# A change to a kernel

A Trainium2 kernel in Tile. Each change is traced through the code before it is run; then its result is given, and at the end why.

## The inputs

From the reference program:

~~~python
D_MODEL = 1024
BATCH = 1
SEQ = 512
DEPTH = 1
CTX_LEN = 256
GRID_W = 64
EPS = 1e-6
HG_HEADS = 4
HG_DK = 128
HG_DV = 128
HG_KDIM = HG_HEADS * HG_DK
HG_WIDTH = HG_HEADS * HG_DV
CHUNK = 32
HY_WIDTH = 512
HY_SHORT = 3
HY_EMB = 33
HY_FILTER_HIDDEN = 64
HY_FILTER_SCALE = 0.05
HY_DECAY_TARGET = 1e-2
HY_FAST_PCT = 0.3
HY_SLOW_PCT = 1.5
SPLIT_POINTS = (HG_KDIM, 2 * HG_KDIM, 3 * HG_KDIM, 3 * HG_KDIM + HG_WIDTH,
                3 * HG_KDIM + 2 * HG_WIDTH, 3 * HG_KDIM + 2 * HG_WIDTH + 3 * HY_WIDTH)
IN_WIDTH = 3 * HG_KDIM + 2 * HG_WIDTH + 3 * HY_WIDTH + 2 * D_MODEL
N_GROUPS = 4
EXPERTS_PER_GROUP = 8
TOP_K = 2
D_EXPERT = 512
kernel_name = "hybrid_hgrn2_hyena_hmoe_dit_block"
F32 = jnp.float32
~~~

The reference program's inputs, by name, type and shape:

~~~text
x: float32 [1, 512, 1024]
c: float32 [1, 1024]
ctx: float32 [1, 256, 1024]
c_ctx: float32 [1024]
ada_w: float32 [1, 1024, 6144]
ada_b: float32 [1, 6144]
norm1_g: float32 [1, 1024]
norm2_g: float32 [1, 1024]
w_in: float32 [1, 1024, 6144]
hgrn_lb: float32 [2, 2, 512]
hgrn_norm_g: float32 [1, 128]
hy_conv_w: float32 [1, 3, 1536]
hy_conv_b: float32 [1, 1536]
hy_filt_w1: float32 [1, 33, 64]
hy_filt_b1: float32 [1, 64]
hy_filt_freq1: float32 [1, 64]
hy_filt_w2: float32 [1, 64, 64]
hy_filt_b2: float32 [1, 64]
hy_filt_freq2: float32 [1, 64]
hy_filt_w3: float32 [1, 64, 1024]
hy_d: float32 [1, 512]
w_proj_a: float32 [1, 512, 1024]
w_proj_b: float32 [1, 512, 1024]
w_out: float32 [1, 1024, 1024]
moe_router_g_w: float32 [1, 1024, 4]
moe_router_g_b: float32 [1, 4]
moe_router_e_w: float32 [1, 4, 1024, 8]
moe_router_e_b: float32 [1, 4, 8]
moe_w_gate: float32 [1, 4, 8, 1024, 512]
moe_w_up: float32 [1, 4, 8, 1024, 512]
moe_w_down: float32 [1, 4, 8, 512, 1024]
final_norm_g: float32 [1024]
~~~

## The kernel

This version passes the check below. Parts that the changes do not touch are left out, as marked.

~~~python
import math
from contextlib import ExitStack
import concourse.bass as bass
import concourse.tile as tile
from concourse import mybir
from concourse.bass import ds
from concourse._compat import with_exitstack
F32 = mybir.dt.float32
F32R = mybir.dt.float32r
BF = mybir.dt.bfloat16
I32 = mybir.dt.int32
AF = mybir.ActivationFunctionType
OP = mybir.AluOpType
AX = mybir.AxisListType
P = 128
T = 512
NT = 4
TC = 256
D = 1024
KD = 8
H = 4
EPS = 1e-6
NE = 32
CAP = 64
NEXTRA = 15
NA = 19
NB = 23
NJ = 14
NU = 3
N8 = 10
FIX = 4
# ... lines 32 to 34 left out
PRIO = 150
LEAD = 2
BIG = 16
LAG = 4
NV = 5
TWO_PI_HI = 6.28125
TWO_PI_LO = 2.0 * math.pi - 6.28125
MAGIC = 12582912.0
C_ID, C_MF, C_MD, C_ONE, C_TRI, C_TOK, C_I8, C_I32, C_HALF, C_N = 0, 128, 256, 288, 416, 544, 548, 556, 588, 590
@with_exitstack
def kernel_body(ctx: ExitStack, tc: tile.TileContext, a, out, dbg=None):
    nc = tc.nc
    V, G = nc.vector, nc.gpsimd
    dbg = dbg or {}
    PSUM = bass.MemoryType.PSUM
    NOSYNC = mybir.DependencyInfo(mybir.DependencyClass.NoSync, mybir.DependencyReason.DATA)
    def dump(name, tile_ap, idx=None):
        if name in dbg:
            dst = dbg[name] if idx is None else dbg[name][idx]
            nc.sync.dma_start(dst, tile_ap)
    const = ctx.enter_context(tc.tile_pool(name="const", bufs=1))
    dram = ctx.enter_context(tc.tile_pool(name="dram", bufs=1, space=bass.MemoryType.DRAM))
    pp = ctx.enter_context(tc.tile_pool(name="pp", bufs=1, space=PSUM))
    base = ctx.enter_context(tc.tile_pool(name="base", bufs=1))
    mid = ctx.enter_context(tc.tile_pool(name="mid", bufs=1))
    front = ExitStack()
    fp = front.enter_context(tc.tile_pool(name="front", bufs=1))
    def ps_mm(shape=(P, 512)):
        return pp.tile(list(shape), F32, name="ps_mm", tag="mm", bufs=4)
    def ps_t(shape=(P, 512)):
        return pp.tile(list(shape), F32, name="ps_t", tag="t", bufs=4)
    def th(name, shape=(P, 512), dt=F32):
        return fp.tile(list(shape), dt, name=name, tag="h", bufs=NB)
    def tj(name, shape=(P, 512), dt=F32):
        return fp.tile(list(shape), dt, name=name, tag="j", bufs=NJ)
    def ts(name, shape=(P, 512), dt=F32):
        return fp.tile(list(shape), dt, name=name, tag="s", bufs=3)
    def ta(name, shape=(P, 2, 512), dt=F32):
        return mid.tile(list(shape), dt, name=name, tag="a", bufs=NA)
    def unit(name, shape, dt=F32):
        return base.tile(list(shape), dt, name=name, tag="w8", bufs=NU)
    gate, users = [None], []
    def act(o, i, f, **kw):
        r = nc.scalar.activation(o, i, f, **kw)
        if f not in (AF.Copy, AF.Identity, AF.Square):
            users.append(r)
            if gate[0] is not None:
                tc.add_manual_dep(r.ins, gate[0].ins.name, NOSYNC, reason="activation table")
        return r
    def act_set(name):
        p = nc.scalar.preload_act_table_set(name)
        for r in users:
            tc.add_manual_dep(p.ins, r.ins.name, NOSYNC, reason="activation table")
        users.clear()
        gate[0] = p
    EXPLN, SIGM, SILU = "natural_log_exp_and_others", "sigmoid_and_others", "silu_and_others"
    def mm(o, l, r, start=True, stop=True):
        nc.tensor.matmul(o, l, r, start=start, stop=stop)
    def mm3(o, l, r, start, stop):
        mm(o, l[1], r[0], start, False)
        mm(o, l[0], r[1], False, False)
        mm(o, l[0], r[0], False, stop)
    def split(view, shape):
        hi = fp.tile(list(shape), F32R, name="wh", tag="wh", bufs=2)
        lo = fp.tile(list(shape), F32R, name="wl", tag="wl", bufs=2)
        act(hi, view, AF.Copy)
        V.tensor_sub(lo, view, hi)
        return hi, lo
    def later(r):
        return tc.keep_in_program_order(r)
    cst = const.tile([P, C_N], F32, name="cst")
# ... lines 106 to 110 left out
    cT = const.tile([P, 2, KD], F32, name="cT")
# ... lines 112 to 120 left out
    eps_t = const.tile([P, 1], F32, name="eps_t")
# ... lines 122 to 138 left out
    zero = const.tile([P, 512], BF, name="zero")
    V.memset(zero, 0.0)
    def warm(n):
        p = ps_t()
        for i in range(n):
            mm(p, zero[:, 0:P], zero)
    V.tensor_copy(fw[0:33, 0, 64:P], fw[0:33, 0, 0:64])
    V.tensor_copy(fw[0:64, 1, 64:P], fw[0:64, 1, 0:64])
    pf = const.tile([P, 4], F32, name="pf")
    prm = const.tile([P, P], F32, name="prm")
    def cw(w, n):
        return prm[:, w * 12 + n:w * 12 + n + 1]
    def cb(n):
        return prm[:, 36 + n:37 + n]
    def hyd(n):
        return prm[:, 48 + n:49 + n]
    ng = prm[:, 68:69]
    xs_d = dram.tile([T, D], F32, name="xs_d")
    mrow_d = dram.tile([4, D], F32, name="mrow_d")
    ada_v = a["ada_w"][0].rearrange("(p k) n -> p k n", k=KD)
    w_in_v = a["w_in"][0].rearrange("(k p) n -> p k n", p=P)
    def columns2(c0, c1):
        w = unit("wi", (P, 2, KD, P))
        nc.sync.dma_start(w[:, 0], w_in_v[:, :, c0:c0 + P])
        nc.sync.dma_start(w[:, 1], w_in_v[:, :, c1:c1 + P])
        return w[:, 0], w[:, 1]
    def columns(c0):
        w = unit("wi", (P, KD, 256))
        nc.sync.dma_start(w, w_in_v[:, :, c0:c0 + 256])
        return w[:, :, 0:P], w[:, :, P:2 * P]
    xts = []
# ... lines 170 to 188 left out
    def ada_row(k):
        for j in range(4):
            mm(pada[32 * j:32 * j + 32], ccs[:, k, :], aws[k][:, j * 512:(j + 1) * 512], k == 0, k == KD - 1)
# ... lines 192 to 200 left out
    ccs = const.tile([P, KD, 32], F32, name="ccs")
# ... lines 202 to 205 left out
    def sin_layer(ps, b, f, nm):
        x = tj(nm + "a")
        V.tensor_scalar(x, ps, pf[:, b:b + 1], pf[:, f:f + 1], op0=OP.add, op1=OP.mult)
        n = tj(nm + "n")
        V.tensor_scalar(n, x, 1.0 / (2.0 * math.pi), MAGIC, op0=OP.mult, op1=OP.add)
        V.tensor_scalar(n, n, MAGIC, None, op0=OP.subtract)
        V.scalar_tensor_tensor(x, n, -TWO_PI_HI, x, op0=OP.mult, op1=OP.add)
        V.scalar_tensor_tensor(x, n, -TWO_PI_LO, x, op0=OP.mult, op1=OP.add)
        V.tensor_scalar(x, x, 3.1415925, -3.1415925, op0=OP.min, op1=OP.max)
        s = tj(nm + "s")
        act(s, x, AF.Sin)
        return s
# ... lines 218 to 228 left out
    def rstd_of(x, nm, junk, n=D):
        ss = const.tile([P, 1], F32, name=nm + "s", tag="st", bufs=8)
        act(junk, x, AF.Square, accum_out=ss)
        act(ss, ss, AF.Ln, scale=1.0 / n, bias=eps_t)
        r = const.tile([P, 1], F32, name=nm + "r", tag="st", bufs=8)
        act(r, ss, AF.Exp, scale=-0.5)
        return r
    hp, hm, xn = [], [], []
    def filters(m):
        for j, (dst, nm) in enumerate(((hp, "hp"), (hm, "hm"))):
            ph = ps_t()
            mm(ph, h2f[:, m * P:(m + 1) * P], w3[:, j])
            x = tj(f"{nm}{m}")
            V.tensor_mul(x, ph, dec[m])
            dst.append(x)
    def normed(i):
        r = rstd_of(xts[i], "x", th("junk", (P, D), BF))
        xn.append(ta("xn", (P, D)))
        V.tensor_scalar(xn[i], xts[i], r, None, op0=OP.mult)
    def dft_steps(b, srcs_c, srcs_s, new, r, hold=False):
        for cs, src in ((0, srcs_c), (2, srcs_s)):
            p2 = []
            for par in range(2):
# ... lines 252 to 255 left out
                if par == 0:
                    yield
            if hold and cs:
                yield
            o = th("dto")
            act(o, p2[1], AF.Copy)
# ... lines 262 to 267 left out
            r += [x, y]
            yield
    def dft(b, srcs_c, srcs_s, new):
        r = []
        for _ in dft_steps(b, srcs_c, srcs_s, new, r):
            pass
        return r
    def new_a():
        t = ta("spec")
        return t[:, 0], t[:, 1]
# ... lines 278 to 305 left out
    VLO = (0, 2, 4, 6)
    def turned(k, pool):
        p = pool()
        for i in range(NT):
            nc.tensor.transpose(p[:, i * P:(i + 1) * P], xn[i][:, k * P:(k + 1) * P], ident)
        return p
# ... lines 312 to 320 left out
    gc = const.tile([P, 2, KD], F32, name="gc")
    sc = const.tile([P, 2, KD], F32, name="sc")
    def by_k(x):
        return x.rearrange("p (j k) -> p k j", k=4)
    def shift_scale(j):
        V.tensor_add(by_k(sc[:, j]), pc[:, :, 0, :, j], by_k(prm[:, 81:89]))
        V.tensor_add(by_k(gc[:, j]), pc[:, :, 1, :, j], by_k(prm[:, 89:97]))
        V.scalar_tensor_tensor(gc[:, j], gc[:, j], 1.0, prm[:, 73:81], op0=OP.add, op1=OP.mult)
# ... lines 329 to 332 left out
    ws = [[fp.tile([P, KD, P], F32R, name=n, tag=n, bufs=2) for n in ("wh", "wl")] for w in firsts]
    pair = [ps_mm() for w in ws]
    def high(j):
        act(ws[j][0], firsts[j], AF.Copy)
    def low(j, eng):
        eng.tensor_sub(ws[j][1], firsts[j], ws[j][0])
    def partial(j, k):
        hi, lo = ws[j]
        mm3(pair[j], (hi[:, k], lo[:, k]), (hT[k][:, 0], hT[k][:, 1]), k == 0, k == KD - 1)
    raw = []
    def ready(k):
        if k + 5 < KD:
            pre.append(turned(k + 5, (ps_t, ps_mm, ps_t)[k]))
        raw.append(ts("hraw"))
        g, s = gc[:, 0, k:k + 1], sc[:, 0, k:k + 1]
        V.tensor_scalar(raw[k], pre[k], g, s, op0=OP.mult, op1=OP.add)
        hT.append(ta("hT", dt=F32R))
        act(hT[k][:, 0], pre[k], AF.Identity, scale=g, bias=s)
    def rest(k):
        (V if k in VLO else G).tensor_sub(hT[k][:, 1], raw[k], hT[k][:, 0])
# ... lines 353 to 372 left out
    def parts_of(w):
        return split(w, (P, KD, P))
    def times_x(w):
        p = ps_mm()
        for k in range(KD):
            mm3(p, (w[0][:, k], w[1][:, k]), (hT[k][:, 0], hT[k][:, 1]), k == 0, k == KD - 1)
        return p
    def times_ctx(w):
        q = ps_mm((P, TC))
        for k in range(KD):
            mm3(q, (w[0][:, k], w[1][:, k]), (hcT[k // 2][:, k % 2, 0], hcT[k // 2][:, k % 2, 1]), k == 0, k == KD - 1)
        return q
    def proj(w):
        return times_x(parts_of(w))
    def conv3(u, p, n):
        act(u, p, AF.Identity, scale=cw(1, n), bias=cb(n))
        V.scalar_tensor_tensor(u[:, 1:T], p[:, 0:T - 1], cw(0, n), u[:, 1:T], op0=OP.mult, op1=OP.add)
        V.scalar_tensor_tensor(u[:, 0:T - 1], p[:, 1:T], cw(2, n), u[:, 0:T - 1], op0=OP.mult, op1=OP.add)
    hcT = []
    def norm_ctx():
        cts = []
        for i in range(2):
# ... lines 395 to 398 left out
            cts.append(x)
        yield
        for kk in range(KD // 2):
            p = ps_t((P, 2, TC))
# ... lines 403 to 413 left out
            hcT.append(t)
            yield
    def weights():
        for j in range(1, 4):
            yield from columns2(2560 + P * j, 3072 + P * j)
        for j in range(0, 4, 2):
            yield from columns(3584 + P * j)
        yield from columns2(512, 1024)
    ut2 = [ta("u") for j in range(2)]
    u = [ut2[j // 2][:, j % 2] for j in range(4)]
# ... lines 424 to 426 left out
    def evac(n, p):
        if n < 8:
            j = n // 2
            if n % 2 == 0:
                conv3(u[j], p, j)
            else:
                x1 = tj("x1")
                conv3(x1, p, 4 + j)
                G.tensor_mul(u[j], u[j], x1)
        else:
            conv3(x0[n - 8], p, n)
# ... lines 438 to 442 left out
    def advance(n):
        nonlocal last
        p = times_x(seq.pop(0))
        seq.append(parts_of(next(wsrc)))
        evac(n - 1, last)
        last = p
# ... lines 449 to 467 left out
    Y = []
    def product(b, r):
# ... lines 470 to 472 left out
        for re, s, kr, ks in ((re0, s0, kr0, ks0), (re1, s1, kr1, ks1)):
# ... lines 474 to 481 left out
            pr.append((yr, re))
            yield
        (yr0, ys0), (yr1, ys1) = pr
        A, B, C, Dd = (th(f"Y{n}{b}") for n in range(4))
# ... lines 486 to 489 left out
        Y.append((A, B, C, Dd))
        yield
    def new_j():
        return tj("dx"), tj("dy")
# ... lines 494 to 514 left out
    Z, ZC, VB, VC, Q, S = {}, {}, {}, {}, {}, {}
    def gate_of(h, d, w):
        p, q = times_x(w), times_ctx(w)
        if d == 0:
            ZC[h] = tj("zc", (P, 2, TC))
        Z[d, h] = tj("z")
        act(Z[d, h], p, AF.Copy)
        V.tensor_copy(ZC[h][:, d], q)
# ... lines 523 to 544 left out
    lbc = const.tile([P, 3, 8], F32, name="lbc")
    mx = const.tile([P, 8], F32, name="lbm")
    V.tensor_max(mx, prm[:, 52:60], prm[:, 60:68])
    e01 = const.tile([P, 2, 8], F32, name="lbe")
# ... lines 549 to 555 left out
    def lb(d, h):
        return lbc[:, 0, d * 4 + h:d * 4 + h + 1]
    def oml(d, h):
        return lbc[:, 1, d * 4 + h:d * 4 + h + 1]
    smask = fp.tile([P, T + 32], F32, name="smask")
# ... lines 561 to 602 left out
    at = fp.tile([P, 4, P], F32, name="at")
    atd = fp.tile([P, 4, 32], F32, name="atd")
# ... lines 605 to 618 left out
        act(r, r, AF.Exp)
        V.scalar_tensor_tensor(r, ZC[h][:, d], oml(d, h), r, op0=OP.mult, op1=OP.mult)
        p = ps_t((P, TC))
        for b in range(2):
            nc.tensor.transpose(p[:, b * P:(b + 1) * P], r[:, b * P:(b + 1) * P], ident)
        kt = th("ckt", (P, TC))
        act(kt, p, AF.Copy)
        s = S2[h][:, d]
        S[d, h] = s
        p = ps_t((P, P))
        for b in range(2):
            mm(p, kt[:, b * P:(b + 1) * P], VC[h][:, b], b == 0, b == 1)
        V.tensor_copy(s[:, 0 if d == 0 else 3, :], p)
    def r4(x):
        return x.rearrange("p (b l c) -> p b l c", l=4, c=32)
    def r16(x):
        return x.rearrange("p (j c) -> p j c", c=32)
    def gla(d, h, lf):
        kk, q = Z[d, h], Q[h]
        c = th("c")
        if d == 0:
            V.tensor_tensor_scan(c, smask[:, 0:T], lf, 0.0, op0=OP.mult, op1=OP.add)
            mid, end = 16, 31
        else:
            V.tensor_tensor_scan(c[:, ::-1], smask[:, 1:T + 1][:, ::-1], lf[:, ::-1], 0.0, op0=OP.mult, op1=OP.add)
            mid, end = 15, 0
        c16 = r16(c)
        Qp = th("Qp")
        V.tensor_sub(r16(Qp), c16, c16[:, :, mid:mid + 1].to_broadcast([P, 16, 32]))
        Ke = th("Ke")
        V.tensor_sub(r16(Ke), c16[:, :, end:end + 1].to_broadcast([P, 16, 32]), c16)
        E = const.tile([P, 4, 4], F32, name="E", tag="E", bufs=2)
        act(E, c[:, end::32].rearrange("p (b l) -> p b l", l=4), AF.Exp)
        Kp = th("Kp")
        act(Kp, Qp, AF.Exp, scale=-1.0)
        act(Qp, Qp, AF.Exp)
        act(Ke, Ke, AF.Exp)
        Qe = c
        act(Qe, c, AF.Exp)
        V.tensor_mul(Qp, Qp, q)
        V.scalar_tensor_tensor(Kp, kk, oml(d, h), Kp, op0=OP.mult, op1=OP.mult)
        V.tensor_mul(Qe, Qe, q)
        V.scalar_tensor_tensor(Ke, kk, oml(d, h), Ke, op0=OP.mult, op1=OP.mult)
        F = const.tile([P, 4, 16], F32, name="F", tag="F", bufs=2)
        G.memset(F, 1.0)
        G.tensor_copy(F[:, :, 1], E[:, :, 0])
        G.tensor_mul(F[:, :, 2], E[:, :, 0], E[:, :, 1])
        G.tensor_mul(F[:, :, 3], F[:, :, 2], E[:, :, 2])
        G.tensor_copy(F[:, :, 6], E[:, :, 3])
        G.tensor_mul(F[:, :, 5], E[:, :, 2], E[:, :, 3])
        G.tensor_mul(F[:, :, 4], F[:, :, 5], E[:, :, 1])
        G.tensor_mul(F[:, :, 8], F[:, :, 2], F[:, :, 5])
        e1, e2 = E[:, :, 1], E[:, :, 2]
        if d == 0:
            G.tensor_copy(F[:, :, 10], e1)
            G.tensor_mul(F[:, :, 11], e1, e2)
            G.tensor_copy(F[:, :, 13], e2)
            up, dn = F[:, :, 0:4], F[:, :, 4:8]
        else:
            G.tensor_mul(F[:, :, 9], e1, e2)
            G.tensor_copy(F[:, :, 10], e2)
            G.tensor_copy(F[:, :, 12], e1)
            up, dn = F[:, :, 4:8], F[:, :, 0:4]
        fa, fb = F[:, :, 9:12], F[:, :, 12:14]
        KU = th("KU")
        G.tensor_mul(r4(KU), r4(Ke), dn[:, :, :, None].to_broadcast([P, 4, 4, 32]))
        Za = th("Za")[:, 0:384].rearrange("p (b l c) -> p b l c", l=3, c=32)
        sa = slice(1, 4) if d == 0 else slice(0, 3)
        G.tensor_mul(Za, r4(Qe)[:, :, sa], fa[:, :, :, None].to_broadcast([P, 4, 3, 32]))
        Zb = th("Zb")[:, 0:256].rearrange("p (b l c) -> p b l c", l=2, c=32)
        sb = slice(2, 4) if d == 0 else slice(0, 2)
        G.tensor_mul(Zb, r4(Qe)[:, :, sb], fb[:, :, :, None].to_broadcast([P, 4, 2, 32]))
        Zi = th("Zi")
        G.tensor_mul(r4(Zi), r4(Qe), up[:, :, :, None].to_broadcast([P, 4, 4, 32]))
        bs = (0, 1, 2) if d == 0 else (3, 2, 1)
        pk = ps_t((P, 3, P))
        for n, b in enumerate(bs):
            nc.tensor.transpose(pk[:, n], KU[:, b * P:(b + 1) * P], ident)
        kut = th("kut")[:, 0:384].rearrange("p (b c) -> p b c", c=P)
        act(kut, pk, AF.Copy)
        pu = ps_t((P, 3, P))
        for n, b in enumerate(bs):
            mm(pu[:, n], kut[:, n], VB[h][:, b])
        s = S[d, h]
        for n, b in enumerate(bs):
            nb = b + 1 if d == 0 else b - 1
            V.scalar_tensor_tensor(s[:, nb], s[:, b], F[:, b, 8:9], pu[:, n], op0=OP.mult, op1=OP.add)
        ps = ps_t((P, 4, P))
        for b in range(4):
            for i in range(4):
                k = slice(b * P + 32 * i, b * P + 32 * i + 32)
                o = ps[32 * i:32 * i + 32, b]
                if d == 0:
                    mm(o[:, 32 * i:32 * i + 32], Kp[:, k], Qp[:, k])
                    if i == 0:
                        mm(o[:, 32:128], Ke[:, k], Za[:, b])
                    elif i == 1:
                        mm(o[:, 64:128], Ke[:, k], Zb[:, b])
                    elif i == 2:
                        mm(o[:, 96:128], Ke[:, k], Qe[:, b * P + 96:b * P + 128])
                else:
                    mm(o[:, 96:128], Kp[:, k], Qp[:, k])
                    if i == 3:
                        mm(o[:, 0:96], Ke[:, k], Za[:, b])
                    elif i == 2:
                        mm(o[:, 0:64], Ke[:, k], Zb[:, b])
                    elif i == 1:
                        mm(o[:, 0:32], Ke[:, k], Qe[:, b * P:b * P + 32])
        if d == 1:
            V.tensor_mul(atd, ps[:, :, 96:128], maskd[:, None, :].to_broadcast([P, 4, 32]))
        for i in range(4):
            pr = slice(32 * i, 32 * i + 32)
            if d == 0:
                V.tensor_mul(at[pr, :, 32 * i:], ps[pr, :, 32 * i:],
                             maskf[pr, 32 * i:][:, None, :].to_broadcast([32, 4, P - 32 * i]))
            else:
                if i > 0:
                    V.tensor_copy(at[pr, :, 0:32 * i], ps[pr, :, 0:32 * i])
                x = at[pr, :, 32 * i:32 * i + 32]
                V.tensor_add(x, x, atd[pr])
        return Zi
    def core(h, sgc, sg):
        for d in range(2):
            ctx_state(d, h, sgc[:, d])
        zf = gla(0, h, sg[0])
        zb = gla(1, h, sg[1])
        po = ps_t()
        for b in range(4):
            o = po[:, b * P:(b + 1) * P]
            v = VB[h][:, b]
            mm(o, v, at[:, b], True, False)
            mm(o, S[0, h][:, b], zf[:, b * P:(b + 1) * P], False, False)
            mm(o, S[1, h][:, b], zb[:, b * P:(b + 1) * P], False, True)
        ot = th("ot")
        V.tensor_scalar(ot, po, ng, None, op0=OP.mult)
        sq = th("sq")
        act(sq, po, AF.Square)
        pm = ps_t()
        mm(pm, ones_m, sq)
        V.tensor_copy(sq, pm)
        return ot, sq
    def readout(ot, sq):
        act(sq, sq, AF.Ln, bias=eps_t)
        act(sq, sq, AF.Exp, scale=-0.5)
        V.tensor_mul(ot, ot, sq)
        return ot
    O = {}
    late = None
    proj_head(0)
    for h in range(4):
        r = sig_head(h)
        if late is not None:
            O[h - 1] = readout(*late)
        late = core(h, *r)
        if h < 3:
            proj_head(h + 1)
    wp_v = [a[n][0].rearrange("(k p) n -> p k n", p=P) for n in ("w_proj_a", "w_proj_b")]
    def branch_cols(j, c0):
        w = unit("wp", (P, 4, 512))
        nc.sync.dma_start(w, wp_v[j][:, :, c0:c0 + 512])
        return [w[:, :, i * P:(i + 1) * P] for i in range(4)]
    def times_y(w, y):
        p = ps_mm()
        for k in range(4):
            mm3(p, (w[0][:, k], w[1][:, k]), y[k], k == 0, k == 3)
        return p
    ada = dict(n=0)
    def ada_step():
        half, k = divmod(ada["n"], KD)
        ada["n"] += 1
        c0 = 2048 + 2048 * half
        if k == 0:
            ada["acc"] = [th("acc") for j in range(4)]
        for j in range(4):
            w, acc = th("ada"), ada["acc"][j]
            nc.sync.dma_start(w, ada_v[:, k, c0 + j * 512:c0 + (j + 1) * 512])
            if k == 0:
                V.tensor_scalar(acc, w, ccs[:, k, 0:1], None, op0=OP.mult)
            else:
                V.scalar_tensor_tensor(acc, w, ccs[:, k, 0:1], acc, op0=OP.mult, op1=OP.add)
    def ada_end():
        if ada["n"] % KD or "acc" not in ada:
            return
        acc, half = ada.pop("acc"), ada["n"] // KD - 1
        c0 = 2048 + 2048 * half
        brow = th("brow")
        G.memset(brow, 0.0)
        nc.scalar.dma_start(brow[0:128:32], a["ada_b"][0, c0:c0 + 2048].rearrange("(j n) -> j n", n=512))
        p = ps_t()
        for j in range(4):
            mm(p[32 * j:32 * j + 32], ones_m[:, 0:32], acc[j])
        mr = th("mr")
        V.scalar_tensor_tensor(mr, p, float(P), brow, op0=OP.mult, op1=OP.add)
        nc.scalar.dma_start(mrow_d.rearrange("m (j n) -> (m j) n", n=512)[4 * half:4 * half + 4], mr[0:128:32])
    gr = []
    for c in range(2):
        for w in columns(2048 + 256 * c):
            x = tj("g")
            act(x, proj(w), AF.Copy)
            gr.append(x)
            ada_step()
    def gates():
        for j, c0 in ((1, 5120), (0, 4096)):
            for n in range(8):
                if n % 2 == 0:
                    wg = columns(c0 + n * P)
                if n % 4 == 0:
                    wb = branch_cols(j, n * P)
                yield split(wg[n % 2], (P, KD, P))
                yield split(wb[n % 4], (P, 4, P))
    O[3] = readout(*late)
    act_set(SIGM)
    order.enter_context(tc.manual_schedule(engines={mybir.EngineType.PE, mybir.EngineType.DVE}))
    gsrc = gates()
    seq = [next(gsrc), next(gsrc)]
    def advance(f, y=None):
        p = f(seq.pop(0)) if y is None else f(seq.pop(0), y)
        seq.extend(w for w in [next(gsrc, None)] if w is not None)
        return p
    ya, gb = [], []
    for n in range(8):
        x, e = tj("gb"), tj("gs")
        act(e, advance(times_x), AF.Sigmoid)
        ada_end()
        p = advance(times_y, yb)
        V.tensor_mul(x, p, e)
        gb.append(x)
        ada_step()
        if n < 4:
            s = th("sgg")
            act(s, gr[n], AF.Sigmoid)
            G.tensor_mul(s, s, gr[n])
            V.tensor_mul(s, s, O[n])
            dump("y_a", s, n)
            hl = ta("ya", dt=F32R)
            act(hl[:, 0], s, AF.Copy)
            G.tensor_sub(hl[:, 1], s, hl[:, 0])
            ya.append((hl[:, 0], hl[:, 1]))
    w_out_v = a["w_out"][0].rearrange("(k p) d -> p k d", p=P)
    def out_raw(kk, hf):
        w = unit("wo", (P, 4, 512))
        nc.sync.dma_start(w, w_out_v[:, 4 * kk:4 * kk + 4, hf * 512:(hf + 1) * 512])
        return w
    def halves(hi, lo, w):
        act(hi, w, AF.Copy)
        V.tensor_sub(lo, w, hi)
        return hi, lo
    def row(m, tile_):
        nc.gpsimd.dma_start(tile_, mrow_d[m:m + 1, :].to_broadcast([P, D]))
    mix, wo0, es = [], [], []
    def mixed(n):
        hl = ta("mix", dt=F32R)
        act(hl[:, 0], es[n], AF.Copy)
        V.tensor_sub(hl[:, 1], es[n], hl[:, 0])
        mix.append((hl[:, 0], hl[:, 1]))
    for n in range(8):
        e = tj("ga")
        act(e, advance(times_x), AF.Sigmoid)
        ada_end()
        p = advance(times_y, ya)
        V.tensor_mul(e, e, p)
        G.tensor_add(e, e, gb[n])
        dump("mixed", e, n)
        es.append(e)
        if n < 4:
            ada_step()
        if n > 0:
            mixed(n - 1)
        if n in (3, 5):
            w = out_raw(n // 4, 0)
            for k in range(4):
                wo0.append(halves(th("woh", dt=F32R), th("wol", dt=F32R), w[:, k]))
    mixed(7)
    order.close()
    act_set(EXPLN)
    xacc = []
    for i in range(NT):
        x = ta("xacc", (P, D))
        nc.scalar.dma_start(x, xs_d[i * P:(i + 1) * P, :])
        xacc.append(x)
    gt1 = fp.tile([P, D], F32, name="gt1", tag="wh", bufs=2)
    row(0, gt1)
    raw1 = [out_raw(kk, 1) for kk in range(2)]
    wr = ts("wr", (P, KD, 36))
    later(nc.scalar.dma_start(wr[:, :, 0:4], a["moe_router_g_w"][0].rearrange("(k p) g -> p k g", p=P)))
    for g in range(4):
        later(nc.scalar.dma_start(wr[:, :, 4 + 8 * g:12 + 8 * g], a["moe_router_e_w"][0, g].rearrange("(k p) e -> p k e", p=P)))
    c0 = const.tile([P, 36], F32, name="c0")
    later(nc.scalar.dma_start(c0[:, 0:4], a["moe_router_g_b"].to_broadcast([P, 4])))
    later(nc.scalar.dma_start(c0[:, 4:36], a["moe_router_e_b"].rearrange("o g e -> o (g e)").to_broadcast([P, 32])))
    L = const.tile([P, NT, 36], F32, name="L")
    ss = const.tile([P, 2, NT], F32, name="ss")
    def add_x(i, hf, p):
        xs = xacc[i][:, hf * 512:(hf + 1) * 512]
        V.tensor_add(xs, xs, p)
        act(p, xs, AF.Square, accum_out=ss[:, hf, i:i + 1])
    def out_proj(i, hf, wo):
        p = ps_mm()
        for n in range(KD):
            k = (n + 6 * hf) % KD
            mm3(p, tuple(m[:, i * P:(i + 1) * P] for m in mix[k]), wo[k], n == 0, n == KD - 1)
            if n < KD - 1:
                yield
        if hf == 0:
            t = tj("wt")
            V.tensor_mul(t, p, gt1[:, 0:512])
            p = t
        xs = xacc[i][:, hf * 512:(hf + 1) * 512]
        V.tensor_add(xs, xs, p)
        act(p, xs, AF.Square, accum_out=ss[:, hf, i:i + 1])
        yield
    def steps(g, n=KD):
        for i in range(n):
            next(g)
    def router(i, hf):
        p = ps_t((P, 4, P))
        for j in range(4):
            nc.tensor.transpose(p[:, j], xacc[i][:, hf * 512 + j * P:hf * 512 + (j + 1) * P], ident)
        xT = ts("xT", (P, 4, P))
        if i % 2:
            V.tensor_copy(xT, p)
        else:
            act(xT, p, AF.Copy)
        p = ps_t((P, 36))
        for j in range(4):
            mm(p, xT[:, j], wr[:, 4 * hf + j], j == 0, j == 3)
        if hf == 0:
            V.tensor_copy(L[:, i], p)
        else:
            V.tensor_add(L[:, i], L[:, i], p)
    def modulation():
        mrk = th("mrk", (P, P))
        nc.gpsimd.dma_start(mrk[0:16], mrow_d[1:3].rearrange("m (k p) -> (m k) p", p=P))
        later(nc.gpsimd.dma_start(mrk[16:24], a["norm2_g"][0].rearrange("(k p) -> k p", p=P)))
        mk = const.tile([P, 3, KD], F32, name="mk")
        p = ps_t((P, 24))
        nc.tensor.transpose(p, mrk[0:24], ident[0:24, 0:24])
        V.tensor_copy(mk.rearrange("p m k -> p (m k)"), p)
        V.scalar_tensor_tensor(mk[:, 1], mk[:, 1], 1.0, mk[:, 2], op0=OP.add, op1=OP.mult)
        mp = const.tile([P, 3, KD], F32, name="mp")
        nc.gpsimd.dma_start(mp[:, 0:2], mrow_d[1:3].rearrange("m (p k) -> p m k", k=KD))
        later(nc.gpsimd.dma_start(mp[:, 2], a["norm2_g"][0].rearrange("(p k) -> p k", k=KD)))
        G.tensor_mul(mp[:, 1], mp[:, 1], mp[:, 2])
        G.tensor_add(mp[:, 1], mp[:, 1], mp[:, 2])
        s2w = ta("s2w", (P, KD, P))
        V.tensor_copy(s2w, mk[:, 0][:, :, None].to_broadcast([P, KD, P]))
        p = ps_t((P, 36))
        for k in range(KD):
            mm(p, s2w[:, k], wr[:, k], k == 0, k == KD - 1)
        V.tensor_add(c0, c0, p)
        V.tensor_tensor(wr, wr, mk[:, 1][:, :, None].to_broadcast([P, KD, 36]), op=OP.mult)
        return mk, mp
    mk, mp = modulation()
    wo1 = []
    for i in range(NT):
        steps(out_proj(i, 0, wo0))
        for k in range(2 * i, 2 * i + 2):
            if k < 6:
                hl = tj("woh", dt=F32R), tj("wol", dt=F32R)
            else:
                hl = fp.tile([P, 2, 512], F32R, name="wo", tag=("wh", "wl")[k - 6], bufs=2)
                hl = hl[:, 0], hl[:, 1]
            w = raw1[k // 4][:, k % 4]
            G.tensor_mul(w, w, gt1[:, 512:1024])
            wo1.append(halves(*hl, w))
        if i > 0:
            router(i - 1, 0)
    V.tensor_scalar(ss[:, 0], ss[:, 0], 1.0 / D, EPS, op0=OP.mult, op1=OP.add)
    wsrc = [a["moe_w_gate"][0].rearrange("g j (p k) f -> (g j) p k f", k=8),
            a["moe_w_up"][0].rearrange("g j (p k) f -> (g j) p k f", k=8),
            a["moe_w_down"][0].rearrange("g j (p k) d -> (g j) p k d", k=4)]
    def fetch_a(u, e, half):
        w = [ta("ew", (P, 2, 512)) for i in range(2)]
        for i in range(2):
            nc.sync.dma_start(w[i], wsrc[u][e][:, 4 * half + 2 * i:4 * half + 2 * i + 2])
        return [w[i // 2][:, i % 2] for i in range(4)]
    hh2 = []
    def finish(i):
        router(i, 1)
        r = const.tile([P, 1], F32, name="r2", tag="st", bufs=8)
        act(r, ss[:, 1, i:i + 1], AF.Ln, scale=1.0 / D, bias=ss[:, 0, i:i + 1])
        act(r, r, AF.Exp, scale=-0.5)
        V.scalar_tensor_tensor(L[:, i], L[:, i], r, c0, op0=OP.mult, op1=OP.add)
        dump("x_new", xacc[i], i)
        hi, lo = ta("h2h", (P, D), F32R), ta("h2l", (P, D), F32R)
        act(hi, xacc[i], AF.Copy, scale=r)
        if i < NT - 1:
            V.scalar_tensor_tensor(lo, xacc[i], r, hi, op0=OP.mult, op1=OP.subtract)
        else:
            t = ta("h2", (P, D))
            act(t, xacc[i], AF.Copy, scale=r)
            G.tensor_sub(lo, t, hi)
        hh2.append((hi, lo))
    router(NT - 1, 0)
    early = [fetch_a(1, e, 1) for e in range(2)]
    g = [out_proj(i, 1, wo1) for i in range(NT)]
    steps(g[0])
    steps(g[1], 4)
    finish(0)
    steps(g[1], 4)
    steps(g[2], LEAD)
    for n in range(KD - LEAD):
        steps(g[2], 1)
        steps(g[3], 1)
        if n == 1:
            finish(1)
    steps(g[3], LEAD - 1)
    finish(2)
    steps(g[3], 1)
    finish(3)
    dump("L", L)
    front.close()
    stream = ctx.enter_context(tc.tile_pool(name="stream", bufs=1, reuse_waits="tile"))
    post = ctx.enter_context(tc.tile_pool(name="post", bufs=1, reuse_waits="tile"))
    def pt_(name, shape, tag=None, bufs=1, dt=F32):
        return post.tile(list(shape), dt, name=name, tag=tag or name, bufs=bufs)
    def unit2(name, shape, n):
        if n < NV:
            return stream.tile(list(shape), F32, name=name, tag="va", bufs=NV)
        return post.tile(list(shape), F32, name=name, tag="vb", bufs=N8 - NV)
    gt2 = ta("gt2", (P, D))
    row(3, gt2)
    i8 = cst[:, C_I8:C_I8 + 8]
    i32 = cst[:, C_I32:C_I32 + 32]
    def rt(name, shape, dt=F32):
        return pt_(name, [P] + list(shape), dt=dt)
    tri_b = rt("tri_b", (P,), BF)
    V.tensor_copy(tri_b, cst[:, C_TRI:C_TRI + P])
    one_b = rt("one_b", (P,), BF)
    V.memset(one_b, 1.0)
    iota = rt("iota", (T,))
    G.iota(iota, pattern=[[1, T]], base=1, channel_multiplier=0, allow_small_or_imprecise_dtypes=True)
    def one_hot(pl, n):
        oh = pt_("oh", (P, NT, 4, CAP), "oh", 1, F32R)
        V.tensor_tensor(oh[:, :, 0:n], iota[:, None, None, 0:CAP].to_broadcast([P, NT, n, CAP]),
                        pl[:, :, :, None].to_broadcast([P, NT, n, CAP]), op=OP.is_equal)
        return oh
    def first_max(x, n, nm):
        m = rt(nm + "m", (NT,))
        V.tensor_reduce(m, x, axis=AX.X, op=OP.max)
        v = rt(nm + "v", (NT, n))
        V.tensor_tensor(v, x, m[:, :, None].to_broadcast([P, NT, n]), op=OP.is_ge)
        V.scalar_tensor_tensor(v, v, -8.0, i8[:, None, 0:n].to_broadcast([P, NT, n]), op0=OP.mult, op1=OP.add)
        mi = rt(nm + "i", (NT,))
        V.tensor_reduce(mi, v, axis=AX.X, op=OP.min)
        oh = rt(nm + "o", (NT, n))
        V.tensor_tensor(oh, v, mi[:, :, None].to_broadcast([P, NT, n]), op=OP.is_equal)
        return oh, m
    ohg, gm = first_max(L[:, :, 0:4], 4, "rg")
    le = L[:, :, 4:36].rearrange("p t (g e) -> p t g e", g=4)
    prod = pt_("prod", [P, NT, 4, 8], "r32", 2)
    V.tensor_tensor(prod, le, ohg[:, :, :, None].to_broadcast([P, NT, 4, 8]), op=OP.mult)
    el = rt("el", (NT, 8))
    V.tensor_reduce(el, prod.rearrange("p t g e -> p t e g"), axis=AX.X, op=OP.add)
    oh1, m1 = first_max(el, 8, "r1")
    el2 = rt("el2", (NT, 8))
    V.scalar_tensor_tensor(el2, oh1, -1e30, el, op0=OP.mult, op1=OP.add)
    oh2, m2 = first_max(el2, 8, "r2")
    A2 = rt("A2", (NT, 4, 8), BF)
    A1 = rt("A1", (NT, 4, 8), BF)
    A = rt("A", (NT + 1, NE), BF)
    V.memset(A[:, NT], 0.0)
    ohgb = ohg[:, :, :, None].to_broadcast([P, NT, 4, 8])
    V.tensor_tensor(A1, ohgb, oh1[:, :, None, :].to_broadcast([P, NT, 4, 8]), op=OP.mult)
    V.tensor_tensor(A2, ohgb, oh2[:, :, None, :].to_broadcast([P, NT, 4, 8]), op=OP.mult)
    A1f, A2f = (x.rearrange("p t g e -> p t (g e)") for x in (A1, A2))
    V.tensor_add(A[:, 0:NT], A1f, A2f)
    pq = ps_t((P, NT + 1, NE))
    mm(pq, tri_b, A, True, False)
    for i in range(NT):
# ... lines 1089 to 1100 left out
    W = rt("W", (2, NT))
# ... lines 1102 to 1117 left out
    def expert(s):
        if s < FIX:
            return s
        if s not in swap:
            swap[s] = nc.values_load(ids[0:1, s:s + 1], engines=[mybir.EngineType.SP], min_val=0, max_val=NE - 1)
        return swap[s]
    def fetch(u, e, half):
        k = 4 if u < 2 else 2
        n = ring[0] % (NU + N8)
        ring[0] += 1
        w = unit("ew", (P, k, 2048 // k)) if n < NU else unit2("ew", (P, k, 2048 // k), n - NU)
        ks = slice(k * half, k * half + k)
        if isinstance(e, int):
            nc.sync.dma_start(w, wsrc[u][e][:, ks])
        else:
            nc.sync.dma_start(w, wsrc[u][ds(e, 1)].rearrange("o p k f -> (o p) k f")[:, ks])
        return [w[:, i] for i in range(k)]
    def load2(u, j):
        r = [[], []]
        for half in range(2):
            for hh in range(2):
                r[hh] += early[hh] if u == 1 and half == 1 and j == 0 else fetch(u, expert(2 * j + hh), half)
        return r
    def slot_info(oh, sel, auxs):
        p = ps_t((P, 2))
        for hh in range(2):
            for i in range(NT):
                mm(p[64 * hh:64 * hh + 64], oh[:, i, sel[hh]].bitcast(F32), auxs[hh][:, i, :], i == 0, i == NT - 1)
        si = pt_("si", (P, 4), "si", 4)
        V.tensor_copy(si[:, 0:2], p)
        return si
    def spread(si, half=None):
        o = pt_("ohw", (P, T), "ohw", 2, F32R)
        if half is None:
            V.tensor_scalar(o, iota, si[:, 0:1], None, op0=OP.is_equal)
        else:
            V.tensor_scalar(o, iota, si[:, 0:1], half, op0=OP.is_equal, op1=OP.mult)
        return o
# ... lines 1156 to 1172 left out
    def infos(oh, q):
        return [slot_info(oh, (2 * m, 2 * m + 1), [aux[:, :, 4 * q + 2 * m + hh] for hh in range(2)])
                for m in range(2)]
    def prepare(q):
        oh = one_hot(place[:, :, 4 * q:4 * q + 4], 4)
        xg = [ta("xg", (P, KD, P)) for m in range(2)]
        gather(oh, 4, xg, (0, KD))
        return list(zip(xg, infos(oh, q)))
# ... lines 1181 to 1198 left out
    def turn(hd):
        p = ps_t((P, 4, P))
        for k in range(4):
            nc.tensor.transpose(p[:, k], hd[:, k::4], ident)
        hT = pt_("hT", (P, 4, P), "hT", 1)
        act(hT, p, AF.Copy)
        return hT
    def parts(yf, n):
        yh, yl = ta("yh", dt=F32R), ta("yl", dt=F32R)
        for hf in range(n):
            act(yh[:, hf], yf[:, hf], AF.Copy)
            G.tensor_sub(yl[:, hf], yf[:, hf], yh[:, hf])
        return yh, yl
    def down(j, hT, si, he=None, sie=None):
        w = load2(2, j)
        py = [ps_mm() for hf in range(2)]
# ... lines 1215 to 1227 left out
    def add(i, hf, ow, yh, yl):
        p = ps_t()
        mm(p, ow[:, i * P:(i + 1) * P], yl, True, False)
        mm(p, ow[:, i * P:(i + 1) * P], yh, False, True)
        xs = xacc[i][:, hf * 512:(hf + 1) * 512]
        V.tensor_add(xs, xs, p)
    def spread(si, half=None):
        o = pt_("ohw", (P, T), "ohw", 2, F32R)
        if half is None:
            V.tensor_scalar(o, iota, si[:, 0:1], None, op0=OP.is_equal)
        else:
            V.tensor_scalar(o, iota, si[:, 0:1], half, op0=OP.is_equal, op1=OP.mult)
        return o
    def add_back(si, yh, yl):
        ow = spread(si)
        for i in range(NT):
            for hf in range(2):
                add(i, hf, ow, yh[:, hf], yl[:, hf])
    def one_gather(pl, au):
        oh = one_hot(pl, 1)
        xe = ta("xe", (P, KD, P))
        gather(oh, 1, [xe], (0, KD))
        return xe, slot_info(oh, (0, 0), [au, au])
    def one_mm(xe, w):
        p = ps_mm((P, P, 2))
        for k in range(KD):
            for hh in range(2):
                mm(p[64 * hh:64 * hh + 64], xe[:, k, 0:CAP],
                   w[k].rearrange("p (c k) -> p c k", k=4)[:, :, 2 * hh:2 * hh + 2], k == 0, k == KD - 1)
        return p
    def one_hidden(ge):
        t = ta("he").rearrange("p a b -> p (a b)")
        hd, hT = t[:, 0:256].rearrange("p (c k) -> p c k", k=2), t[:, 256:512].rearrange("p (k a b) -> p k a b", k=2, a=2)
        act(hd, ge[0], AF.Silu)
        V.tensor_mul(hd, hd, ge[1])
        p = ps_t((P, 2, 2, CAP))
        for k in range(2):
            nc.tensor.transpose(p[:, k], hd[:, :, k], ident)
        act(hT, p, AF.Copy)
        return hT
    def one_down(hT, w, si):
        py = ps_mm()
        for k in range(4):
            for hf in range(2):
                mm(py[64 * hf:64 * hf + 64], hT[:, k % 2, k // 2], w[k][:, hf * 512:(hf + 1) * 512], k == 0, k == 3)
        yf = ta("y")
        for hf in range(2):
            r = slice(64 * hf, 64 * hf + 64)
            V.scalar_tensor_tensor(yf[r, 0], py[r], si[r, 1:2], gt2[r, hf * 512:(hf + 1) * 512],
                                   op0=OP.mult, op1=OP.mult)
        return parts(yf, 1)
    def one_add(si, yh, yl):
        for hf in range(2):
            ow = spread(si, cst[:, C_HALF + hf:C_HALF + hf + 1])
            for i in range(NT):
                add(i, hf, ow, yh[:, 0], yl[:, 0])
# ... lines 1284 to 1321 left out
    def exchange(x, n, nm):
        sb, nb = (sel[:, m][:, None, :].to_broadcast([P, n, NE]) for m in range(2))
        t = pt_("t", (P, NT, NE), "r32", 2)[:, 0:n]
        v = rt(nm, (n, 2))
        V.tensor_tensor(t, x, sb, op=OP.mult)
        V.tensor_reduce(v[:, :, 0], t, axis=AX.X, op=OP.add)
        V.tensor_copy(v[:, :, 1], x[:, :, BIG])
        V.tensor_tensor(t, sb, v[:, :, 1:2].to_broadcast([P, n, NE]), op=OP.mult)
        V.tensor_tensor(x, x, nb, op=OP.mult)
        V.tensor_tensor(x, x, t, op=OP.add)
        V.tensor_copy(x[:, :, BIG], v[:, :, 0])
# ... lines 1333 to 1349 left out
    JB = BIG // 2
    xg, si = ready.pop(0)
    y, be, bs = None, None, None
# ... lines 1353 to 1389 left out
_INS = ['x', 'c', 'ctx', 'c_ctx', 'ada_w', 'ada_b', 'norm1_g', 'norm2_g', 'w_in', 'hgrn_lb', 'hgrn_norm_g',
# ... lines 1391 to 1412 left out
    def emb(n):
        g = (np.arange(n, dtype=f)[:, None] * om[None, :]).astype(np.float64)
        return np.concatenate([np.sin(g), np.cos(g)], axis=1).astype(f)
# ... lines 1416 to 1441 left out
def build(nc, inputs, dbg_shapes=None):
    import numpy as _np
    arrays, aps = {}, {}
    for name in _INS:
        arrays[f"in_{name}_dram"] = _np.ascontiguousarray(inputs[name])
    for name, v in constants().items():
        arrays[f"in_{name}_dram"] = v
    for key, v in arrays.items():
        aps[key[3:-5]] = nc.dram_tensor(key, v.shape, mybir.dt.from_np(v.dtype), kind="ExternalInput").ap()
    out = nc.dram_tensor("out_0_dram", (1, T, D), F32, kind="ExternalOutput").ap()
    dbg = {k: nc.dram_tensor(f"dbg_{k}", s, F32, kind="ExternalOutput").ap() for k, s in (dbg_shapes or {}).items()}
    with tile.TileContext(nc) as tc:
        kernel_body(tc, aps, out, dbg)
    return arrays
def kernel(**inputs):
    import concourse.bacc as _bacc
    from concourse.bass_utils import run_bass_kernel_spmd as _run
    nc = _bacc.Bacc("TRN2", target_bir_lowering=False, num_devices=1)
    arrays = build(nc, inputs)
    r = _run(nc, [arrays], core_ids=[0])
    return r.results[0]["out_0_dram"]
~~~

## The check

Each version is built for the chip and then run in the instruction-level simulator with its race detector on. The run must end, and the outputs must be finite and agree with the reference within bounds. A version can fail by a data race, a semaphore race, a deadlock, NaN or inf, wrong values, a read of memory that it has not written, or a refusal by the build. The simulator fills memory that was never written with NaN and refuses most reads of bytes that still belong to an earlier tile. Tile gives a tile its slot at its first write; tiles of one tag take their slots in the order in which the code first writes them, while other ready work may be reordered; a deadlock over slots is found when the kernel is built. The race detector takes semaphore waits and drains, with what follows from them, as order. Queue order serves between TensorE's matmuls and transposes, except in the row-tile case below; on another engine it does not order a compute instruction's write after an earlier compute instruction's read, whatever the distance. It also counts as data races, when nothing orders them, two engines on one PSUM bank and 32-partition quadrant, reads included; two matmuls from different row tiles of one tiling mode into one bank and quadrant; and two Pool instructions in which different Q7 cores both read or both write the same 16 partitions, the cores being counted from each operand's start partition. A wait on an engine's compute instruction covers its earlier compute instructions. Most reads of SBUF or PSUM bytes last written under another tensor's name are refused, padding included.

## Change 1, to the kernel above

~~~diff
--- before.py
+++ after.py
@@ -816,16 +816,27 @@
             x = tj("g")
             act(x, proj(w), AF.Copy)
             gr.append(x)
-            ada_step()
+            if c == 1:
+                ada_step()
     def gates():
-        for j, c0 in ((1, 5120), (0, 4096)):
+        wg, wb = {}, {}
+        def gate_cols(j, n):
+            if j < 2:
+                wg[j, n] = columns((5120, 4096)[j] + n * P)
+        gate_cols(0, 0)
+        for j in range(2):
+            wb[j, 0] = branch_cols(1 - j, 0)
+            gate_cols(j, 2)
             for n in range(8):
-                if n % 2 == 0:
-                    wg = columns(c0 + n * P)
-                if n % 4 == 0:
-                    wb = branch_cols(j, n * P)
-                yield split(wg[n % 2], (P, KD, P))
-                yield split(wb[n % 4], (P, 4, P))
+                yield split(wg[j, n // 2 * 2][n % 2], (P, KD, P))
+                if n == 1:
+                    gate_cols(j, 4)
+                if n == 5:
+                    gate_cols(j + 1, 0)
+                yield split(wb[j, n // 4 * 4][n % 4], (P, 4, P))
+                if n == 3:
+                    wb[j, 4] = branch_cols(1 - j, 4 * P)
+                    gate_cols(j, 6)
     O[3] = readout(*late)
     act_set(SIGM)
     order.enter_context(tc.manual_schedule(engines={mybir.EngineType.PE, mybir.EngineType.DVE}))
@@ -839,11 +850,12 @@
     for n in range(8):
         x, e = tj("gb"), tj("gs")
         act(e, advance(times_x), AF.Sigmoid)
-        ada_end()
         p = advance(times_y, yb)
         V.tensor_mul(x, p, e)
         gb.append(x)
-        ada_step()
+        for i in range(1 if n < 2 else 2):
+            ada_step()
+            ada_end()
         if n < 4:
             s = th("sgg")
             act(s, gr[n], AF.Sigmoid)
@@ -874,18 +886,15 @@
     for n in range(8):
         e = tj("ga")
         act(e, advance(times_x), AF.Sigmoid)
-        ada_end()
         p = advance(times_y, ya)
         V.tensor_mul(e, e, p)
         G.tensor_add(e, e, gb[n])
         dump("mixed", e, n)
         es.append(e)
-        if n < 4:
-            ada_step()
         if n > 0:
             mixed(n - 1)
-        if n in (3, 5):
-            w = out_raw(n // 4, 0)
+        if n in (4, 6):
+            w = out_raw(n // 2 - 2, 0)
             for k in range(4):
                 wo0.append(halves(th("woh", dt=F32R), th("wol", dt=F32R), w[:, k]))
     mixed(7)
~~~

### Trace

1. The diff, hunk by hunk.
 - `gr` loop: `ada_step()` runs only for `c == 1`. Touches tag "h" (`ada`, `acc`).
 - `gates()`: fetches of `wi` and `wp` tiles (tag "w8", 3 slots) move ahead of use and are kept in dicts `wg` and `wb`.
 - First gate loop: one or two `ada_step()` calls, each followed by `ada_end()` (tag "h", one `ps_t` bank, `mrow_d`).
 - Second gate loop: no ada calls. `out_raw` moves from n = 3, 5 to n = 4, 6, with index `n // 2 - 2`.

2. Number of ada steps.
 - Old: 4 in the `gr` loop, 8 in loop one, 4 in loop two, so 16.
 - New: c == 1 has two w, so 2. Loop one gives 1 + 1 + 6*2 = 14, total 16. `divmod(n, KD)` therefore covers half 0 and half 1 with k 0..7 each.

3. Is `ada_end` met exactly at 8 and 16?
 - The counter after each n: n=0: 3, n=1: 4, n=2: 5, 6, n=3: 7, 8. At 8, `ada["n"] % KD` is 0 and "acc" is present, so half = 0 is written.
 - n=4: 9, 10. Step 9 has k == 0 and makes a fresh `acc`, after the pop. n=5: 12, n=6: 14, n=7: 15, 16. At 16, half = 1.
 - With the end inside the inner loop, no k == 0 step can overwrite an unfinished `acc`. Both halves of `mrow_d` are written before `row(0, gt1)`, `modulation()` and `row(3, gt2)` in program order, so Tile sees write before read. The removed calls in loop two have nothing left to finish.

4. Gate keys and columns.
 - `gate_cols(j, n)` uses `(5120, 4096)[j] + n * P`, and `branch_cols(1 - j, ...)` gives branch 1 with 5120 and branch 0 with 4096, the old pairing.
 - The reads are `wg[j, n // 2 * 2]`, keys 0, 2, 4, 6. Fetches: 0 before the loop or at j-1, n == 5; 2 at the head; 4 after n=1's first yield; 6 at n == 3. The reads at n = 4 and n = 6 come later.
 - `wb[j, 0]` is fetched at the head and `wb[j, 4]` at n == 3, before n = 4. For j = 1, `wg[1, 0]` comes from j=0, n=5. `gate_cols(2, 0)` is stopped by `if j < 2`, so no KeyError or tuple index error.

5. Do three "w8" slots suffice, or does a fetch wait for a later reader?
 - Head j=0: wg00, wb00, wg02 fill three slots. The earlier `columns` tiles of `gr` had all splits issued in the `gr` loop.
 - n=1: wg00[1] is split, then wg04 is fetched into wg00's slot. Live: wb00, wg02, wg04.
 - n=3: wg02[1] and wb00[3] are split before the resume that fetches wb04 and wg06. Two free slots, two fetches. Live: wg04, wb04, wg06.
 - n=5: wg04[1] is split, then wg10 takes its place. Live: wb04, wg06, wg10.
 - n=7 ends wg06 and wb04. Head j=1: wb10 and wg12 take those two. The j=1 pass repeats the pattern, without a fetch at n=5.
 - Every fetch waits only for readers issued earlier in the code.

6. Where do the `out_raw` tiles fall?
 - `seq` starts with 2 items and each gate iteration yields 2 more. Loop two n=4 is global iteration 12, so 28 items exist, 12 of j=1, meaning n=0..5 complete. Live: wb14, wg16. The third slot was left by wg14, whose last split is item 11 of j=1, and `out_raw(0, 0)` takes it.
 - At old position n=3 the generator would have issued 26, with wg14[1] not yet split: three live. The move to 4 closes that.
 - n=6 is iteration 14: 32 items, all splits issued. `out_raw(1, 0)` fits. `raw1` then adds two, making three with the first already split by `halves`.
 - Index: 4 // 2 - 2 = 0, 6 // 2 - 2 = 1. `wo0` gets k 0..3, then 4..7, the old order.

7. Tag "h", 23 slots.
 - Loop one at n=3: 4 `acc`, the `ada` tiles in flight, `brow`, `mr`, remaining `O`, `sgg`. The essential live ones are about ten. Each `ada` tile frees after its own VectorE operation.
 - Loop two: 16 `woh`/`wol` with no `acc` left, where the old code could hold `acc` beside the first eight. `mrk` makes 17. Tile shape is at most 2 KiB, unchanged.
 - Whether hyena tiles under left-out lines keep slots here cannot be seen; the new demand at these points is no larger than the old in loop two, and the first `acc` starts later.

8. In-order PE and DVE: can the added `ada_end` close a cycle?
 - DVE order at n=3: `tensor_mul(x, p, e)`, acc step 7, acc step 8, `mr`. PE order: `times_y`, then four matmuls reading `acc`, then the next `times_x`.
 - The four matmuls wait for step 8 on DVE, and that waits for DMA and for x, which waits for the earlier `times_y`. `mr` waits for those matmuls. All edges point backward in code order, so no cycle.
 - `brow` is memset on Pool, then written by a scalar DMA, then read. These are tile accesses, which Tile orders.

9. PSUM in `ada_end`: `p[32 * j:32 * j + 32]` puts the outputs in four quadrants of one bank. The Trainium skill's PSUM page says a `first_mm` clears bits only in the quadrants written, so the four starts do not disturb each other. All contract over 128 partitions from partition 0, hence no differing row tiles. The `mr` read follows the matmuls through a tracked dependency.

10. `wh`/`wl`, 2 slots each: `advance` issues the matmuls of the popped pair before `next(gsrc)` splits a third. The generator makes no extra split while fetching, so at most two pairs are live. The order of items, gate then branch, still matches `times_x` then `times_y`.

11. Name reuse: the new `for i in range(...)` in loop one overwrites `i`, which later loops set again. `ada_end` has a local `p`. `gate_cols` takes its own `n`. No later code reads a changed value.

12. Weighing. No fault was found. The riskiest new access is `out_raw(0, 0)` with early prefetches occupying "w8"; it is closed by `if n in (4, 6)`, which falls after the split of wg14[1]. Next is the prefetch pair at n == 3, closed by the yield of `wb[j, 0][3]` before it. The forecast is that the version passes.

Verdict before the run: it passes the check (chance of passing: 92 in 100).

### Result

The version passed the check.

## Why change 1 passed

A near version deadlocked:

~~~text
DeadlockException: Deadlock detected!
Tile wo_4016 (needed by I-4017, InstDMACopy from kernel.py::872) is waiting for a slot of tag 'w8' of pool 'base' (bufs=3); all of that tag's slots are held by wi_3845, wi_3987, wp_3985.
Tile wh_4113 (needed by I-4115, InstActivation from kernel.py::78) is waiting for a slot of tag 'wh' (without tag= or offset=, a tile's tag is its name) of pool 'front' (bufs=2); all of that tag's slots are held by wh_4060, wh_4078.
If the tiles on a line above must be live at the same time, raise bufs= for their tag or give some of them another tag.
  line 1469, in kernel: arrays = build(nc, inputs)
  line 1462, in build: with tile.TileContext(nc) as tc:
~~~

From that version to this one:

~~~diff
--- before.py
+++ after.py
@@ -894,6 +894,6 @@
         if n > 0:
             mixed(n - 1)
-        if n in (3, 5):
-            w = out_raw(n // 4, 0)
+        if n in (4, 6):
+            w = out_raw(n // 2 - 2, 0)
             for k in range(4):
                 wo0.append(halves(th("woh", dt=F32R), th("wol", dt=F32R), w[:, k]))
~~~

The tight spot is tag "w8", with three slots. `gates()` now prefetches: at `if n == 3:` it takes `wb[j, 4]` and `gate_cols(j, 6)` while the tile of `gate_cols(j, 4)` still has both halves to split. In the second loop, after both `advance` calls of n = 3, 26 items have been yielded, 10 of them for j = 1. The generator stands after n = 4 of that pass, so the split of `wg[1, 4][1]` is not yet issued. All three slots are full.

The near version called `out_raw` there. Its message names that state: `wo_4016` waits on "w8", held by wi_3845, wi_3987 and wp_3985, likely `wg[1, 4]`, `wg[1, 6]` and `wb[1, 4]`. The release needs a split that the code issues only after the `halves` reading the waiting tile. The "wh" wait in the same message is likely a follow-on.

`if n in (4, 6):` puts the fetch after 28 items, 12 for j = 1. The last half of `wg[1, 4]` has then been split and one slot can free. At n = 6 all 32 items are out, and `n // 2 - 2` still gives 0 and 1. That a slot deadlock is found at build is the checker's stated rule, and the message shows it. What holds the late split behind `halves` is not the order of first writes within a tag, since `woh` and `wol` are of tag "h"; it is likely the VectorE order that `manual_schedule` keeps, in which the `V.tensor_sub` of `split` follows that of `halves`.

On a chip. No chip run of this version is shown, and a pass in the simulator leaves that open.

The trace in hindsight. The forecast was right, and step 6 decided it. It counted 28 items at n = 4, and 26 at the old n = 3 with `wg14[1] not yet split: three live`, which matches the three holders in the near version's message. Step 5's slot walk recounts correctly, as do step 2's 16 ada steps and step 3's ends at 8 and 16.

Step 7 rested partly on left-out lines for the earlier holders of tag "h", and its `about ten` was an estimate; the pass settles, for the build, that the 23 slots suffice. The pass also settles step 8's doubt about a cycle through `ada_end`.

To carry over. When a generator prefetches into a tag with few slots, count the items yielded at each outside request for that tag. Where a kept engine order, as under `manual_schedule`, would hold a holder's last reader behind the readers of the waiting tile, check that some holder's last reader is issued, in code order, before that request.
